# A change to a kernel

A Trainium2 kernel in Tile. Each change is traced through the code before it is run; then its result is given, and at the end why.

## The inputs

From the reference program:

~~~python
D_MODEL = 1024
BATCH = 1
SEQ = 1024
DEPTH = 1
PLE_DIM = 256
GLA_HEADS = 4
GLA_DK = D_MODEL // 2 // GLA_HEADS
GLA_DV = D_MODEL // GLA_HEADS
GLA_GATE_RANK = 16
GLA_GATE_TEMP = 16.0
GLA_CHUNK = 64
DSA_HEADS = 16
DSA_HEAD_DIM = D_MODEL // DSA_HEADS
DSA_LATENT = 128
IDX_HEADS = 8
IDX_DIM = 64
TOPK_MAX = 256
Q_BLOCK = 128
D_FF = 2816
CONV_W = 3
LN_EPS = 1e-5
DEEPNORM_ALPHA = (2.0 * DEPTH) ** 0.25
DEEPNORM_BETA = (8.0 * DEPTH) ** -0.25
SPLIT_SIZES = (
    GLA_HEADS * GLA_DK,
    GLA_HEADS * GLA_DK,
    GLA_HEADS * GLA_DV,
    GLA_HEADS * GLA_DV,
    GLA_GATE_RANK,
    DSA_HEADS * DSA_LATENT,
    DSA_LATENT,
    IDX_HEADS * IDX_DIM,
    IDX_DIM,
    IDX_HEADS,
    2 * D_MODEL,
)
IN_COLS = sum(SPLIT_SIZES)
kernel_name = 'hybrid_gla_dsa_convffn_block'
_first_inputs = setup_inputs
_narrow_inputs = setup_inputs
~~~

The reference program's inputs, by name, type and shape:

~~~text
x: float32 [1, 1024, 1024]
p: float32 [1, 1, 1024, 256]
w_in: float32 [1, 1024, 7896]
w_gla_gate_up: float32 [1, 16, 512]
b_gla_gate: float32 [1, 512]
g_gla_norm: float32 [1, 1024]
w_gla_proj: float32 [1, 1024, 1024]
g_ckv_norm: float32 [1, 128]
w_uv: float32 [1, 16, 128, 64]
w_dsa_proj: float32 [1, 1024, 1024]
w_out: float32 [1, 1024, 1024]
ln1_g: float32 [1, 1024]
ln1_b: float32 [1, 1024]
w_up: float32 [1, 1024, 5632]
conv_w: float32 [1, 3, 5632]
conv_b: float32 [1, 5632]
w_down: float32 [1, 2816, 1024]
ln2_g: float32 [1, 1024]
ln2_b: float32 [1, 1024]
w_ple: float32 [1, 256, 1024]
w_ple_gate: float32 [1, 1024, 1024]
ln3_g: float32 [1, 1024]
ln3_b: float32 [1, 1024]
~~~

## The kernel

This version passes the check below. Parts that the changes do not touch are left out, as marked.

~~~python
from contextlib import ExitStack
import concourse.bass as bass
import concourse.tile as tile
from concourse import mybir
from concourse.masks import make_identity
from concourse._compat import with_exitstack
F32 = mybir.dt.float32
F32R = mybir.dt.float32r
F16 = mybir.dt.float16
BF16 = mybir.dt.bfloat16
AF = mybir.ActivationFunctionType
ALU = mybir.AluOpType
PSUM = bass.MemoryType.PSUM
DRAM = bass.MemoryType.DRAM
P = 128
L = 1024
D = 1024
NT = L // P
KT = D // P
HALF = 512
GH, DK, DV, RANK = 4, 128, 256, 16
DH, DC, DHD = 16, 128, 64
IH, ID = 8, 64
TOPK = 256
PLE = 256
FF = 2816
NF = FF // P
EPS = 1e-5
ALPHA = 2.0 ** 0.25
C_GQ, C_GK, C_GV, C_GR, C_GA = 0, 512, 1024, 2048, 3072
C_DQ, C_CKV, C_IQ, C_IK, C_IW, C_GATE = 3088, 5136, 5264, 5776, 5840, 5848
NEG = -3.0e38
TAKEN = -3.4e38
@with_exitstack
def hybrid_block(ctx: ExitStack, tc: tile.TileContext, x, p, w_in, w_gate_up, b_gate, g_gla, w_gla,
# ... lines 36 to 38 left out
    V, S, G, T = nc.vector, nc.scalar, nc.gpsimd, nc.tensor
    tap = tap or (lambda name, ap: None)
    x, p, out = x[0], p[0, 0], out[0]
    def kview(w):
        return w.rearrange("(kt p) c -> p kt c", p=P)
    win_v, wgla_v, wdsa_v, wout_v = (kview(w[0]) for w in (w_in, w_gla, w_dsa, w_out))
    wup_v, wdown_v, wpg_v = (kview(w[0]) for w in (w_up, w_down, w_ple_gate))
    def pool(name, bufs=1, space=bass.MemoryType.SB, stack=ctx, **kw):
        return stack.enter_context(tc.tile_pool(name=name, bufs=bufs, space=space, reuse_waits="tile", **kw))
    cp = pool("const")
    wp = pool("wstream")
    apool = pool("acta", 4)
    dp = ctx.enter_context(tc.tile_pool(name="scratch", bufs=1, space=DRAM))
    PS = {}
    def psum_banks(stack, tag, **kw):
        for name, bufs in kw.items():
            PS[name] = pool(f"ps_{tag}_{name}", bufs, PSUM, stack)
    ident = cp.tile([P, P], F32, name="ident")
    make_identity(nc, ident)
    mhalf = cp.tile([P, 16], F32, name="mhalf")
    G.memset(mhalf, -0.5)
    ones1 = cp.tile([P, 1], F32, name="ones1")
    G.memset(ones1, 1.0)
    early = cp.tile([P, 1], F32, name="early")
    S.activation(early, ones1, AF.Copy)
    uid = [0]
    with tc.tile_pool(name="ps_warm", bufs=1, space=PSUM, reuse_waits="tile") as wps:
        warm = wps.tile([P, P], F32, name="warm")
        for _ in range(16):
            T.transpose(warm, ident, ident)
    def turn_tile(dst, src):
        T.transpose(dst, src, ident)
    def nm(s):
        uid[0] += 1
        return f"{s}_{uid[0]}"
    def bank(kind="mm", shape=(P, HALF)):
        return PS[kind].tile(list(shape), F32, name=nm(kind), tag=kind)
    def hi_of(dst, src, eng, scale=1.0):
        if eng == "A":
            S.activation(dst, src, AF.Copy, scale=scale)
        else:
            (V if eng == "V" else G).tensor_scalar(dst, src, scale, 0.0, ALU.mult, ALU.add)
    def lo_of(dst, src, hi, eng):
        (G if eng == "G" else V).tensor_tensor(out=dst, in0=src, in1=hi.bitcast(F32), op=ALU.subtract)
    def split(hi, lo, src, eh="A", el="V"):
        hi_of(hi, src, eh)
        lo_of(lo, src, hi, el)
    WX = {"more": None, "n": 0}
    def wparts():
        if WX["more"] is None:
            return wp, 4
        WX["n"] += 1
        return (wp, 4) if WX["n"] % 6 in (1, 2, 3, 4) else (WX["more"], 2)
    def wload(view, kt0, nkt, cols, eh="A", el="G", after=None):
        n = sum(b - a for a, b in cols)
        per, sub = 1024 // n, 512 // n
        out_ = []
        for k0 in range(0, nkt, per):
            nk = min(per, nkt - k0)
            raw = wp.tile([P, 1024], F32, name=nm("wr"), tag="wr", bufs=2)
            rv = raw[:, :nk * n].rearrange("p (k c) -> p k c", k=nk)
            o = 0
            with ExitStack() if after is None else tc.issue_after(after.ins):
                for a, b in cols:
                    nc.sync.dma_start(rv[:, :, o:o + b - a], view[:, kt0 + k0:kt0 + k0 + nk, a:b])
                    o += b - a
            for s0 in range(0, nk, sub):
                ns = min(sub, nk - s0)
                pl, nb = wparts()
                hi = pl.tile([P, 512], F32R, name=nm("wh"), tag="wh", bufs=nb)
                lo = pl.tile([P, 512], F32R, name=nm("wl"), tag="wl", bufs=nb)
                split(hi[:, :ns * n], lo[:, :ns * n], raw[:, s0 * n:(s0 + ns) * n], eh, el[len(out_) % len(el)])
                out_.append((hi[:, :ns * n].rearrange("p (k c) -> p k c", k=ns),
                             lo[:, :ns * n].rearrange("p (k c) -> p k c", k=ns), k0 + s0))
        return out_
    def each_k(units):
        for wh, wl, k0 in units:
            for k in range(wh.shape[1]):
                yield wh[:, k], wl[:, k], k0 + k
    def big(pl, tag):
        return [(pl.tile([P, KT, HALF], F32R, name=nm(tag + "h"), tag=tag),
                 pl.tile([P, KT, HALF], F32R, name=nm(tag + "l"), tag=tag)) for _ in range(2)]
    def mm(ps, l, r, start, stop):
        T.matmul(ps, lhsT=l, rhs=r, start=start, stop=stop)
    def mm3(ps, l, r, start, stop):
        mm(ps, l[0], r[0], start, False)
        mm(ps, l[0], r[1], False, False)
        mm(ps, l[1], r[0], False, stop)
    def fm_half(units, src, h, ps):
        for wh, wl, k in each_k(units):
            mm3(ps, (wh, wl), (src[h][0][:, k], src[h][1][:, k]), k == 0, k == KT - 1)
    def tok(src, t):
        h, l = src[t // 4]
        s = slice((t % 4) * P, (t % 4 + 1) * P)
        return h[:, :, s], l[:, :, s]
    def tm_tile(units, lhs, ps, nk=KT):
        for wh, wl, k in each_k(units):
            mm3(ps, (lhs[0][:, k], lhs[1][:, k]), (wh, wl), k == 0, k == nk - 1)
    def rsqrt_of(dst, src, scale, eps, n):
        G.tensor_scalar(dst, src, scale, eps, ALU.mult, ALU.add)
        G.tensor_tensor(out=dst, in0=dst, in1=mhalf[:, :n], op=ALU.pow)
    def quad(a):
        return a.rearrange("p (a b) -> p a b", b=P)
    def transpose_in(dst, t, src):
        h, l = tok(dst, t)
        for g in range(2):
            pt = bank("pt", (P, 4, P))
            for k in range(4):
                c = (g * 4 + k) * P
                turn_tile(pt[:, k], src[:, c:c + P])
            split(h[:, g * 4:g * 4 + 4], l[:, g * 4:g * 4 + 4], pt)
    def bcast_row(pl, vec, n, name, **kw):
        t = pl.tile([P, n], F32, name=name, **kw)
        nc.sync.dma_start(t, vec.unsqueeze(0).to_broadcast([P, n]))
        return t
    def merge(*streams):
        order = []
        for i, st in enumerate(streams):
            st, a, b = st if isinstance(st, tuple) else (st, 0.0, 1.0)
            for j, f in enumerate(st):
                order.append((a + (b - a) * (j + 0.5) / len(st), i, j, f))
        for _, _, _, f in sorted(order, key=lambda o: o[:3]):
            f()
    d_tg = [dp.tile([P, L], F32, name=f"d_tg{j}") for j in range(16)]
    d_oa = [dp.tile([P, L], F32, name=f"d_oa{j}") for j in range(8)]
    d_ob = [dp.tile([P, L], F32, name=f"d_ob{j}") for j in range(8)]
    d_ma = [dp.tile([P, L], F32, name=f"d_ma{j}") for j in range(8)]
    def load_fm_steps(dst, pl, tag, src, g):
        def one(k):
            def f():
                if k == 0:
                    dst.append(tuple(pl.tile([P, KT, HALF], F32R, name=nm(tag + x), tag=tag) for x in "hl"))
                raw = wp.tile([P, 1024], F32, name=nm("wr"), tag="wr", bufs=2)
                for i in range(2):
                    nc.sync.dma_start(raw[:, i * HALF:(i + 1) * HALF], src[k + i][:, g * HALF:(g + 1) * HALF])
                rv = raw.rearrange("p (k c) -> p k c", k=2)
                split(dst[-1][0][:, k:k + 2], dst[-1][1][:, k:k + 2], rv, "A", "VG"[k // 2 % 2])
            return f
        return [one(k) for k in range(0, KT, 2)]
    def load_fm(pl, tag, src):
        dst = []
        for g in range(2):
            for f in load_fm_steps(dst, pl, tag, src, g):
                f()
        return dst
    oa = []
    def ya_steps(j, g):
        st = {}
        def part(k0):
            def f():
                if k0 == 0:
                    if True:
                        ya_weights(j)
                    st["ps"] = bank()
                    st["tg"] = YA["pool"].tile([P, L], F32, name=nm("ya"), tag=YA["tag"], bufs=YA["bufs"])[:, :HALF]
                    nc.sync.dma_start(st["tg"], d_tg[j][:, g * HALF:(g + 1) * HALF])
                for wh, wl, k in each_k(YW[j]):
                    if k0 <= k < k0 + 2:
                        mm3(st["ps"], (wh, wl), (oa[g][0][:, k], oa[g][1][:, k]), k == 0, k == KT - 1)
                if k0 == KT - 2:
                    V.scalar_tensor_tensor(st["tg"], st["tg"], 1.0, st["ps"], ALU.add, ALU.mult)
                    nc.sync.dma_start(d_ma[j][:, g * HALF:(g + 1) * HALF], st["tg"])
            return f
        return [part(k0) for k0 in range(0, KT, 2)]
    YW, YA = {}, {}
    def ya_weights(j):
        if j not in YW:
            YW[j] = wload(wgla_v, 0, KT, [(j * P, (j + 1) * P)], "A", "G")
    ya_order = [(0, 0), (1, 0), (2, 0), (0, 1), (1, 1), (2, 1)] + [(j, g) for j in range(3, 8) for g in range(2)]
    yas = ExitStack()
    xT = big(apool, "A")
    with ExitStack() as mix:
        mp = pool("mix", stack=mix)
        cTh = mp.tile([P, L], F32R, name="cTh")
        cTl = mp.tile([P, L], F32R, name="cTl")
        sp = mix.enter_context(ExitStack())
        scp = pool("score", stack=sp)
        score = [scp.tile([P, (t + 1) * P], F32, name=f"score{t}") for t in range(NT)]
        seg1 = mix.enter_context(ExitStack())
        psum_banks(seg1, "a", mm=4, pt=2, sm=2)
        WX["more"] = pool("wmore", stack=seg1)
        LATE_GATES = 4
        gatep = pool("gates", 2, stack=seg1)
        gaS = gatep.tile([64 + RANK, L], F32R, name="gaS", bufs=1)
        wgS = gatep.tile([64 + RANK, GH * DK], F32R, name="wgS", bufs=1)
        reset = gatep.tile([P, HALF // 2], F32, name="reset", bufs=1)
        G.memset(reset, 1.0)
        G.memset(reset.rearrange("p (c k) -> p c k", k=64)[:, :, 0:1], 0.0)
        for q in (gaS, wgS):
            for c in range(0, q.shape[1], 256):
                hi_of(q[:, c:c + 256], reset[:64 + RANK], "G", 0.0)
        HI1, LO, HI2 = (slice(r, r + RANK) for r in (0, 32, 64))
        def gate_half(j, g, w, place):
            st = {}
            def part(k0):
                def f():
                    if k0 == 0:
                        w[j] = w.get(j) or wload(win_v, 0, KT, [(C_GATE + j * P, C_GATE + (j + 1) * P)], "G", "G")
                        st["ps"] = bank()
                    for wh, wl, k in each_k(w[j]):
                        if k0 <= k < k0 + 2:
                            mm3(st["ps"], (wh, wl), (xT[g][0][:, k], xT[g][1][:, k]), k == 0, k == KT - 1)
                    if k0 == KT - 2:
                        tg = place()
                        S.activation(tg, st["ps"], AF.Tanh, scale=0.5)
                        nc.sync.dma_start(d_tg[j][:, g * HALF:(g + 1) * HALF], tg)
                return f
            return [part(k0) for k0 in range(0, KT, 2)]
        def gates(lo, hi, halves=(0, 1)):
            w = {}
            return [f for j in range(lo, hi) for g in halves
                    for f in gate_half(j, g, w, lambda: gatep.tile([P, HALF], F32, name=nm("tg"), tag="tg"))]
        def run(steps):
            for f in steps:
                f()
        with ExitStack() as c1:
            ip = pool("idx", stack=c1)
            xp = pool("xin", 3, stack=c1)
            misc_cols = [(C_CKV, C_CKV + DC), (C_GA, C_GA + RANK), (C_IW, C_IW + IH), (C_IK, C_IK + ID)]
            NM = DC + RANK + IH + ID
            ms = ip.tile([P, NT, NM + ID], F32, name="ms")
            ssq = ip.tile([P, NT], F32, name="ssq")
            sqj = ip.tile([P, DC], F32, name="sqj")
            mu = None
            for t in range(NT):
                xt = xp.tile([P, D], F32, name=nm("xt"), tag="xt", bufs=2)
                for c in ((0, HALF), (HALF, D)) if t == 0 else ((0, D),):
                    nc.sync.dma_start(xt[:, c[0]:c[1]], x[t * P:(t + 1) * P, c[0]:c[1]])
                transpose_in(xT, t, xt)
                if mu is None:
                    mu = wload(win_v, 0, KT, misc_cols, "A", "V")
            for t in range(NT):
                ps = bank("sm")
# ... lines 272 to 276 left out
            iw = ip.tile([P, NT, IH], F32, name="iw")
            V.tensor_scalar(iw, ms[:, :, DC + RANK:DC + RANK + IH], IH ** -0.5 * ID ** -0.5, 0.0,
                            ALU.mult, ALU.add)
            rms = ip.tile([P, NT], F32, name="rms")
            rsqrt_of(rms, ssq, 1.0 / DC, EPS, NT)
            ikh = ip.tile([P, L], F32R, name="ikh")
            ikl = ip.tile([P, L], F32R, name="ikl")
            for g in range(2):
                s = slice(g * HALF, (g + 1) * HALF)
                pt = bank("pt", (P, 4, P))
                for k in range(4):
                    turn_tile(pt[:, k], ms[:, g * 4 + k, NM - ID:])
                split(quad(ikh[:, s]), quad(ikl[:, s]), pt)
            iqs = ip.tile([P, IH, L], F32R, name="iqs")
            for j in range(4):
                un = wload(win_v, 0, KT, [(C_IQ + j * P, C_IQ + (j + 1) * P)], "A", "G")
                for g in range(2):
                    s = slice(g * HALF, (g + 1) * HALF)
# ... lines 295 to 299 left out
                    hi = xp.tile([P, HALF], F32R, name=nm("xh"), tag="xh", bufs=2)
                    S.activation(hi[ID:], ps[ID:], AF.Copy)
                    V.tensor_copy(iqs[:ID, 2 * j + 1, s], hi[ID:].bitcast(F32))
                    V.tensor_tensor(out=iqs[ID:, 2 * j + 1, s], in0=ps[ID:], in1=hi[ID:].bitcast(F32),
                                    op=ALU.subtract)
            for t in range(NT):
                V.scalar_tensor_tensor(ms[:, t, :DC], ms[:, t, :DC], rms[:, t:t + 1], gck, ALU.mult, ALU.mult)
            for g in range(2):
                s = slice(g * HALF, (g + 1) * HALF)
                pt = bank("pt", (P, 4, P))
                for k in range(4):
                    turn_tile(pt[:, k], ms[:, g * 4 + k, :DC])
                split(quad(cTh[:, s]), quad(cTl[:, s]), pt)
                pt = bank("pt", (P, 4, P))
                for k in range(4):
# ... lines 315 to 319 left out
            def score_step(t, h):
                W = (t + 1) * P
# ... lines 322 to 324 left out
                def f():
                    q = iqs[:, h, t * P:(t + 1) * P]
                    for c in range(nch):
                        s = slice(c * cw, (c + 1) * cw)
                        ps = bank("sm" if (t + h) % 2 else "pt")
                        mm(ps[:, :cw], q, ikh[:, s], True, False)
                        mm(ps[:, :cw], q[:ID], ikl[:ID, s], False, True)
                        rl = xp.tile([P, HALF], F32, name=nm("rl"), tag="rl")
                        S.activation(rl[:, :cw], ps[:, :cw], AF.Relu)
                        if h == 0:
                            V.tensor_scalar(sc[:, s], rl[:, :cw], iw[:, t, h:h + 1], 0.0, ALU.mult, ALU.add)
                        else:
                            V.scalar_tensor_tensor(sc[:, s], rl[:, :cw], iw[:, t, h:h + 1], sc[:, s],
                                                   ALU.mult, ALU.add)
                    if h == IH - 1:
                        G.affine_select(sc[:, t * P:], sc[:, t * P:], pattern=[[-1, P]], compare_op=ALU.is_ge,
                                        fill=NEG, base=0, channel_multiplier=1)
                        tap(f"score{t}", sc)
                return f
            raw = wp.tile([P, 1024], F32, name=nm("wr"), tag="wr", bufs=2)
            for r in (HI1, LO, HI2):
                nc.sync.dma_start(raw[r, :GH * DK], w_gate_up[0])
                hi_of(wgS[r], raw[r, :GH * DK], "A")
            lo_of(wgS[HI2], raw[HI2, :GH * DK], wgS[HI2], "G")
            bg = gatep.tile([P, GH], F32, name="bg", bufs=1)
            nc.sync.dma_start(bg, b_gate[0].rearrange("(h p) -> p h", p=P))
            merge([score_step(t, h) for t in range(NT - 1, 1, -1) for h in range(IH)], gates(0, 8))
            for t in range(2):
                G.memset(score[t], 0.0)
                G.affine_select(score[t][:, t * P:], score[t][:, t * P:], pattern=[[-1, P]],
                                compare_op=ALU.is_ge, fill=NEG, base=0, channel_multiplier=1)
        with ExitStack() as c2:
            hp = pool("gla", stack=c2)
            at = [hp.tile([P, 4, P], F32, name=f"at{i}") for i in range(2)]
# ... lines 359 to 361 left out
            def c64(a):
                return a.rearrange("p (c k) -> p c k", k=64)
            def tck(a):
                return a.rearrange("p (t c k) -> p t c k", c=2, k=64)
            def decay(h):
                z = hp.tile([P, L], F32, name=nm("z"), tag="z")
                b = hp.tile([P, L], F32, name=nm("b"), tag="b")
                for g in range(2):
                    s = slice(g * HALF, (g + 1) * HALF)
                    ps = bank()
                    mm(ps, wgS[:, h * DK:(h + 1) * DK], gaS[:, s], True, True)
                    S.activation(z[:, s], ps, AF.Identity, bias=bg[:, h:h + 1])
                V.scalar_tensor_tensor(b, z, -1.0, z, ALU.mult, ALU.min)
                S.activation(b, b, AF.Exp)
                S.activation(b, b, AF.Ln, bias=ones1)
                V.scalar_tensor_tensor(z, z, 0.0, b, ALU.min, ALU.subtract)
                for g in range(4):
                    s = slice(g * HALF // 2, (g + 1) * HALF // 2)
                    V.tensor_tensor_scan(b[:, s], reset, z[:, s], 0.0, ALU.mult, ALU.add)
                tap(f"bcum{h}", b)
                dec = hp.tile([P, NT, 2], F32, name=nm("dec"), tag="dec", bufs=2)
                S.activation(dec, tck(b)[:, :, :, 63], AF.Exp, scale=I16)
                dec2 = hp.tile([P, NT], F32, name=nm("dec2"), tag="dec2", bufs=2)
                V.tensor_tensor(out=dec2, in0=dec[:, :, 0], in1=dec[:, :, 1], op=ALU.mult)
                e1 = hp.tile([P, L], F32, name=nm("E"), tag="E", bufs=2)
                S.activation(e1, b, AF.Exp, scale=I16)
                e2 = hp.tile([P, L], F32, name=nm("E"), tag="E", bufs=2)
                S.activation(e2, b, AF.Exp, scale=-I16)
                G.tensor_tensor(out=c64(z), in0=c64(b)[:, :, 63:64].to_broadcast([P, 16, 64]), in1=c64(b),
                                op=ALU.subtract)
                S.activation(b, z, AF.Exp, scale=I16)
                return dec, dec2, e1, e2, b
            def project(h, dec, e1, e2, e3):
                qx, kx, v, sg = [], [], [], []
                uq = wload(win_v, 0, KT, [(C_GQ + h * DK, C_GQ + (h + 1) * DK)], "G", "G")
                for g in range(2):
                    s = slice(g * HALF, (g + 1) * HALF)
                    ps = bank()
                    fm_half(uq, xT, g, ps)
                    q = hp.tile([P, 4, 3, 64], F32, name=nm("qx"), tag="qx", bufs=3)
# ... lines 402 to 404 left out
                    G.tensor_tensor(out=q[:, :, 1], in0=q[:, :, 2],
                                    in1=dec[:, g * 4:g * 4 + 4, 0:1].to_broadcast([P, 4, 64]), op=ALU.mult)
                    qx.append(q)
                uk = wload(win_v, 0, KT, [(C_GK + h * DK, C_GK + (h + 1) * DK)], "G", "G")
                for g in range(2):
                    s = slice(g * HALF, (g + 1) * HALF)
                    ps = bank()
                    fm_half(uk, xT, g, ps)
                    k = hp.tile([P, 4, 5, 64], F32, name=nm("kx"), tag="kx", bufs=3)
# ... lines 414 to 417 left out
                    G.tensor_tensor(out=k[:, :, 3], in0=k[:, :, 1],
                                    in1=dec[:, g * 4:g * 4 + 4, 1:2].to_broadcast([P, 4, 64]), op=ALU.mult)
                    kx.append(k)
                un = wload(win_v, 0, KT, [(C_GV + h * DV, C_GV + (h + 1) * DV)], "G", "G")
                for g in range(2):
                    vt = hp.tile([P, 4, DV], F32, name=nm("v"), tag="v", bufs=3)
                    for i2 in range(2):
# ... lines 425 to 427 left out
                        S.activation(vt[:, i2 * 2:i2 * 2 + 2], ps, AF.Copy)
                    v.append(vt)
                gg = hp.tile([P, DV], F32, name=nm("gg"), tag="gg")
                nc.sync.dma_start(gg, g_gla[0, h * DV:(h + 1) * DV].unsqueeze(0).to_broadcast([P, DV]))
                G.tensor_scalar(gg, gg, 0.5, 0.0, ALU.mult, ALU.add)
                un = wload(win_v, 0, KT, [(C_GR + h * DV, C_GR + (h + 1) * DV)], "G", "G")
                for g in range(2):
                    st = hp.tile([P, 4, DV], F32, name=nm("sg"), tag="sg", bufs=2)
                    for i2 in range(2):
                        ps = bank(shape=(P, 2, DV))
                        for i in range(2):
                            tm_tile(un, tok(xT, g * 4 + i2 * 2 + i), ps[:, i])
                        sl = st[:, i2 * 2:i2 * 2 + 2]
                        S.activation(sl, ps, AF.Tanh, scale=0.5)
                        V.scalar_tensor_tensor(sl, sl, 1.0, ps, ALU.add, ALU.mult)
                        G.tensor_tensor(out=sl, in0=sl, in1=gg.unsqueeze(1).to_broadcast([P, 2, DV]), op=ALU.mult)
                    sg.append(st)
                return qx, kx, v, sg
            def flat(a):
                return a.rearrange("p a b -> p (a b)")
            def core(h, dec2, qx, kx, v, sg):
                ssq = hp.tile([P, NT], F32, name=nm("gssq"), tag="gssq", bufs=2)
                rst = hp.tile([P, NT], F32, name=nm("grst"), tag="grst", bufs=2)
                prev = None
                for g in range(2):
                    pa = bank("sm", (P, 4, P))
                    for i in range(4):
                        mm(pa[:64, i, :64], kx[g][:, i, 0], qx[g][:, i, 0], True, True)
                        mm(pa[:, i, 64:], flat(kx[g][:, i, 1:3]), qx[g][:, i, 2], True, True)
                    a = at[g]
                    V.tensor_copy(a[:64, :, :64], pa[:64, :, :64])
                    S.activation(a[:, :, 64:], pa[:, :, 64:], AF.Copy)
                    G.affine_select(a[:64, :, :64], a[:64, :, :64], pattern=[[0, 4], [1, 64]],
                                    compare_op=ALU.is_ge, fill=0.0, base=0, channel_multiplier=-1)
                    G.affine_select(a[:, :, 64:], a[:, :, 64:], pattern=[[0, 4], [1, 64]],
                                    compare_op=ALU.is_ge, fill=0.0, base=64, channel_multiplier=-1)
                    pk = bank("pt", (P, 4, P))
                    for i in range(4):
                        turn_tile(pk[:, i], flat(kx[g][:, i, 3:5]))
                    kt = hp.tile([P, 4, P], F32, name=nm("kt"), tag="kt", bufs=1)
                    S.activation(kt, pk, AF.Copy)
                    for i2 in range(2):
                        po = bank("sm", (P, 2, DV))
                        for i in range(2):
                            t = g * 4 + i2 * 2 + i
                            ti = i2 * 2 + i
                            mm(po[:, i], a[:, ti], v[g][:, ti], True, prev is None)
                            if prev is not None:
                                mm(po[:, i], flat(qx[g][:, ti, 0:2]), prev, False, True)
                            if t < NT - 1:
                                pv = bank("pt")
                                mm(pv[:, :DV], kt[:, ti], v[g][:, ti], True, True)
                                st = hp.tile([P, DV], F32, name=nm("st"), tag="st", bufs=2)
                                if prev is None:
                                    V.tensor_copy(st, pv[:, :DV])
                                else:
                                    V.scalar_tensor_tensor(st, prev, dec2[:, t:t + 1], pv[:, :DV],
                                                           ALU.mult, ALU.add)
                                prev = st
                        t0 = g * 4 + i2 * 2
                        of = hp.tile([P, 2, DV], F32, name=nm("of"), tag="of", bufs=2)
                        for i in range(2):
                            S.activation(of[:, i], po[:, i], AF.Square, accum_out=ssq[:, t0 + i:t0 + i + 1])
                        rsqrt_of(rst[:, t0:t0 + 2], ssq[:, t0:t0 + 2], 1.0 / DV, EPS, 2)
                        for i in range(2):
                            V.scalar_tensor_tensor(of[:, i], po[:, i], rst[:, t0 + i:t0 + i + 1],
                                                   sg[g][:, i2 * 2 + i], ALU.mult, ALU.mult)
                        pt = bank("pt", (P, 2, 2, P))
                        for i in range(2):
                            for vh in range(2):
                                turn_tile(pt[:, vh, i], of[:, i, vh * P:(vh + 1) * P])
                        oT = of
                        S.activation(oT.rearrange("p a (b c) -> p a b c", b=2), pt, AF.Copy)
                        for vh in range(2):
                            nc.sync.dma_start(d_oa[h * 2 + vh][:, t0 * P:(t0 + 2) * P], oT[:, vh])
            dec, dec2, e1, e2, e3 = decay(0)
            run(gates(8, 12))
            for h in range(GH):
                pr = project(h, dec, e1, e2, e3)
                d2 = dec2
                if h + 1 < GH:
                    dec, dec2, e1, e2, e3 = decay(h + 1)
                core(h, d2, *pr)
            run(gates(12, 16 - LATE_GATES) + gates(16 - LATE_GATES, 16, (0,)))
        kp = pool("mask", stack=mix, side="right")
        mask = [kp.tile([P, (t + 1) * P], BF16, name=f"mask{t}") for t in range(NT)]
        for t in range(2):
            V.tensor_copy(mask[t], score[t])
        for pair in ((7, 6), (5, 4), (3, 2)):
            for r in range(TOPK // 8):
                for i, t in enumerate(pair):
                    m8 = mp.tile([P, 8], F32, name=nm("m8"), tag=f"m8_{i}", bufs=1)
                    V.max(m8, score[t])
                    V.match_replace(score[t], m8, score[t], TAKEN)
        for t in range(2, NT):
            V.tensor_scalar(mask[t], score[t], TAKEN, NEG, ALU.not_equal, ALU.mult)
# ... lines 524 to 527 left out
        with ExitStack() as c3:
            psum_banks(c3, "b", mm=6, av=2)
            tp = pool("dsa", stack=c3)
            YA.update(pool=tp, tag="pb", bufs=3)
            SC = DC ** -0.5
            PSC = 2.0 ** 15
            U, Q, QW, O, PB, AV = {}, {}, {}, {}, {}, {}
            turned = [None]
            def up_weights(j):
                def f():
                    raw, uvh, uvl = (tp.tile([P, 4 * DHD], F32R if i else F32, name=nm("uv"), tag=f"uv{i}")
                                     for i in range(3))
                    nc.sync.dma_start(raw.rearrange("p (h d) -> p h d", h=4),
                                      w_uv[0, 4 * j:4 * j + 4].rearrange("h c d -> c h d"))
                    split(uvh, uvl, raw, "G", "G")
                    U[j] = [uvh, uvl]
                return f
            def up_value_steps(j):
                def one(s2):
                    def f():
                        ps = bank(shape=(P, 2, 256))
                        for i in range(2):
                            s = slice((s2 * 2 + i) * P, (s2 * 2 + i + 1) * P)
                            mm3(ps[:, i], (cTh[:, s], cTl[:, s]), U[j][:2], True, True)
                        pv = ps.rearrange("p a (h d) -> p (a h) d", h=4)
                        ut = tp.tile([P, 2, 4, 2, DHD], F32R, name=nm("u"), tag="u", bufs=5)
                        U[j].append(ut)
                        u = ut.rearrange("p a h x d -> p (a h) x d")
                        split(u[:, :, 0], u[:, :, 1], pv)
                    return f
                return [one(s2) for s2 in range(4)]
            def proj_weights(h):
                def f():
                    QW[h] = wload(win_v, 0, KT, [(C_DQ + h * DC, C_DQ + (h + 1) * DC)], "G", "G", turned[0])
                return f
            def proj_steps(h, g):
                st = {}
                def part(k0):
                    def f():
                        if k0 == 0:
                            Q[h, g] = tuple(tp.tile([P, HALF], F32R, name=nm("q"), tag=f"q{i}", bufs=2)
                                            for i in range(2))
                            st["ps"] = bank()
                        for wh, wl, k in each_k(QW[h]):
                            if k0 <= k < k0 + 2:
                                mm3(st["ps"], (wh, wl), (xT[g][0][:, k], xT[g][1][:, k]), k == 0, k == KT - 1)
                        if k0 == KT - 2:
                            split(*Q[h, g], st["ps"])
                    return f
                return [part(k) for k in range(0, KT, 2)]
            def logit_steps(h, r):
                def one(i):
                    def f():
                        if i == 0:
                            PB[h, r] = tp.tile([P, 2 * r + 2, 2, 2, P], F16, name=nm("pt"), tag=f"pt{r}")
                        t, g = 2 * r + i, r // 2
                        W = (t + 1) * P
                        nch = 1 if W <= HALF else 2
                        cw = W // nch
                        qs = slice((t - g * 4) * P, (t - g * 4 + 1) * P)
                        pb = tp.tile([P, L], F32, name=nm("pb"), tag="pb", bufs=3)
                        mx = tp.tile([P, 4], F32, name=nm("mx"), tag="mx", bufs=6)
                        for c in range(nch):
                            s = slice(c * cw, (c + 1) * cw)
                            ps = bank()
                            mm3(ps[:, :cw], (Q[h, g][0][:, qs], Q[h, g][1][:, qs]), (cTh[:, s], cTl[:, s]), True, True)
                            V.tensor_tensor_reduce(out=pb[:, s], in0=ps[:, :cw], in1=mask[t][:, s], scale=-SC,
                                                   scalar=-NEG if c == 0 else mx[:, c - 1:c],
                                                   op0=ALU.add, op1=ALU.min, accum_out=mx[:, c:c + 1])
                        S.activation(pb[:, :W], pb[:, :W], AF.Exp, bias=mx[:, nch - 1:nch], scale=-1.0,
                                     accum_out=mx[:, 3:4])
                        V.tensor_scalar(mx[:, 3:4], mx[:, 3:4], 1.0 / PSC, 0.0, ALU.mult, ALU.add)
                        V.reciprocal(mx[:, 3:4], mx[:, 3:4])
                        ab = tp.tile([P, NT, 2, P], F16, name=nm("ab"), tag="ab", bufs=4)
                        S.activation(ab[:, :t + 1, 0], quad(pb[:, :W]), AF.Copy, scale=mx[:, 3:4])
                        V.scalar_tensor_tensor(ab[:, :t + 1, 1], quad(pb[:, :W]), mx[:, 3:4], ab[:, :t + 1, 0],
                                               ALU.mult, ALU.subtract)
                        turned[0] = nc.sync.dma_start(PB[h, r][:, :t + 1, :, i].rearrange("p s x q -> p (s x) q"),
                                                      ab[:, :t + 1].rearrange("p s x k -> p (s x k)"), transpose=True)
                    return f
                return [one(i) for i in range(2)]
            CV = ["G", "VG", "GVG", "VGGG"]
            def value_steps(h, r):
                pieces = {}
                def conv(p):
                    def f():
                        src = PB[h, r]
                        tt = pieces[p] = tp.tile([P, 2, 2, 2, P], F32R, name=nm("tt"), tag="tt", bufs=3)
                        e = CV[r][p]
                        if p < r:
                            hi_of(tt, src[:, 2 * p:2 * p + 2], e)
                        else:
                            hi_of(tt[:, 0], src[:, 2 * p], e)
                            hi_of(tt[:, 1, :, 1], src[:, 2 * p + 1, :, 1], e)
                    return f
                def add(p):
                    def f():
                        if p == 0 and r % 2 == 0:
                            AV[h, r // 2] = bank("av", (P, 4, P))
                        tt = pieces.pop(p)
                        u = U[h // 4][2 + p]
                        for j in range(2):
                            i0 = 1 if p == r and j == 1 else 0
                            av = AV[h, r // 2][:, 2 * (r % 2) + i0:2 * (r % 2) + 2]
                            uj = u[:, j, h % 4].rearrange("p x d -> p (x d)")
                            first, last = p == 0 and j == 0, p == r and j == 1
                            if not first:
                                mm(av[:DHD], uj[:, :DHD], tt[:, j, 1, i0:], False, False)
                            mm(av, uj, tt[:, j, 0, i0:], first, last)
                            if first:
                                mm(av[:DHD], uj[:, :DHD], tt[:, j, 1, i0:], False, False)
                    return f
                def done():
                    rows = slice(DHD * (h % 2), DHD * (h % 2) + DHD)
                    g = r // 2
                    flat_o = tp.tile([P, HALF], F32, name=nm("obs"), tag="obs", bufs=2)[rows]
                    o = quad(flat_o)
                    av = AV.pop((h, g))
                    S.activation(o, av[DHD:], AF.Copy, scale=1.0 / PSC)
                    V.scalar_tensor_tensor(o, av[:DHD], 1.0 / PSC, o, ALU.mult, ALU.add)
                    O[h, g] = flat_o
                steps = []
                for p in range(r + 2):
                    if p <= r:
                        steps.append(conv(p))
                    if p >= 1:
                        steps.append(add(p - 1))
                return steps + [done] * (r % 2)
            def out_step(h, g):
                def f():
                    rows = slice(DHD * (h % 2), DHD * (h % 2) + DHD)
                    with tc.issue_after(turned[0].ins):
                        nc.sync.dma_start(d_ob[h // 2][rows, g * HALF:(g + 1) * HALF], O.pop((h, g)))
                return f
            LA, LB, VA, VB, LAG, PE_, WL, OL = 0.0, 1.0, 0.0, 1.0, 2, 1.8, 5.9, 2.0
            plan = []
            for j in range(4):
                plan.append(([up_weights(j)], 16 * j - 2.0, 16 * j - 2.0))
                plan.append((up_value_steps(j), 16 * j - 1.9 * (j == 0) + 0.7 * (j > 0), 16 * j + 0.0 * (j == 0) + 3.0 * (j > 0)))
            for h in range(DH):
                plan.append(([proj_weights(h)], 4 * h - WL, 4 * h - WL))
                for g in range(2):
                    plan.append((proj_steps(h, g), 4 * h - 2 + 2 * g, 4 * h - 2 + 2 * g + PE_))
                for r in range(4):
                    i = 4 * h + r
                    plan.append((logit_steps(h, r), i + LA, i + LB))
                    plan.append((value_steps(h, r), i + LAG + VA, i + LAG + VB))
                    if r % 2:
                        plan.append(([out_step(h, r // 2)], i + LAG + OL, i + LAG + OL))
            plan.append((load_fm_steps(oa, apool, "A", d_oa, 0), 60.0, 65.0))
            for n in range(LATE_GATES):
                j, w = 16 - LATE_GATES + n, {}
                steps = gate_half(j, 1, w, lambda: tp.tile([P, L], F32, name=nm("tg"), tag="pb", bufs=3)[:, :HALF])
                plan.append((steps, 62 + n, 63 + n))
            merge(*plan)
    WX.update(more=pool("wmore"), n=0)
    bpool = pool("actb", 4)
    seg3 = ExitStack()
    psum_banks(seg3, "c", mm=6, pt=2)
    YA.update(pool=pool("ya", stack=yas), tag="ya", bufs=2)
    for j in range(2):
        ya_weights(j)
    for f in load_fm_steps(oa, apool, "A", d_oa, 1):
        f()
    for jg in ya_order:
        for f in ya_steps(*jg):
            f()
    yas.close()
    with ExitStack() as c1:
        gp = pool("mixg", 2, stack=c1)
        ob = load_fm(bpool, "B", d_ob)
        mT = big(apool, "A")
        for j in range(8):
            tg = gp.tile([P, L], F32, name=nm("tg"), tag="tg")
            nc.sync.dma_start(tg, d_tg[8 + j])
            ma = gp.tile([P, L], F32, name=nm("ma"), tag="ma")
            nc.sync.dma_start(ma, d_ma[j])
            un = wload(wdsa_v, 0, KT, [(j * P, (j + 1) * P)])
            for g in range(2):
                s = slice(g * HALF, (g + 1) * HALF)
                ps = bank()
                fm_half(un, ob, g, ps)
                V.scalar_tensor_tensor(tg[:, s], tg[:, s], 1.0, ps, ALU.add, ALU.mult)
                V.tensor_tensor(out=ma[:, s], in0=ma[:, s], in1=tg[:, s], op=ALU.add)
                hi_of(mT[g][0][:, j], ma[:, s], "A", 0.5)
                V.scalar_tensor_tensor(mT[g][1][:, j], ma[:, s], 0.5, mT[g][0][:, j].bitcast(F32),
                                       ALU.mult, ALU.subtract)
    rp = pool("resid")
    res = rp.tile([P, NT, D], F32, name="res")
    stats = rp.tile([P, NT, 4, 6], F32, name="stats")
    for t in range(NT):
        nc.sync.dma_start(res[:, t], x[t * P:(t + 1) * P, :])
    def load_gb(pl, g, b):
        return [bcast_row(pl, vec[0], D, nm("gb")) for vec in (g, b)]
    def layer_norm(t, nseg, gb, eps, spread=False, cuts=1):
        r = res[:, t]
        mv = rp.tile([P, 4], F32, name=nm("lnmv"), tag="lnmv", bufs=4)
# ... lines 725 to 737 left out
    def tm_phase(groups, weights, matmuls, combine, finish, extra=None):
        late = []
        for gi, (toks, n, per) in enumerate(groups):
            nseg = 1024 // n
            for cb in range(nseg):
# ... lines 743 to 752 left out
                while late:
                    finish(*late.pop(0))
            late = [(t, nseg) for t in toks]
            if extra is not None:
                extra[gi]()
        while late:
            finish(*late.pop(0))
    FOURS = [(range(4), 256, 2), (range(4, 8), 256, 1)]
    x1T = big(bpool, "B")
    with ExitStack() as c1:
        lp = pool("ln1", stack=c1)
        gb1 = load_gb(lp, ln1_g, ln1_b)
        def fin1(t, nseg):
            layer_norm(t, nseg, gb1, EPS, t in (1, 3, 4, 5))
            tap(f"x1_{t}", res[:, t])
            transpose_in(x1T, t, res[:, t])
        tm_phase(FOURS, lambda c, *e: wload(wout_v, 0, KT, [c], *e),
                 lambda un, t, ps: tm_tile(un, tok(mT, t), ps),
                 lambda ps, rv, *_: V.scalar_tensor_tensor(rv, rv, ALPHA, ps, ALU.mult, ALU.add), fin1)
    seg3.close()
    sizes = [4, 4, 4, 4, 4, 2]
    chunks = [(sum(sizes[:i]), sum(sizes[:i + 1])) for i in range(len(sizes))]
    def down_tile(act, un, t, ps, nk):
        s = slice(t * P, (t + 1) * P)
        for wh, wl, k in each_k(un):
            mm3(ps, (act[0][:, k, s], act[1][:, k, s]), (wh, wl), k == 0, k == nk - 1)
    def add_down(ci, rv, ps):
        if ci == 0:
            V.scalar_tensor_tensor(rv, rv, ALPHA, ps, ALU.mult, ALU.add)
        else:
            V.tensor_tensor(out=rv, in0=rv, in1=ps, op=ALU.add)
    with ExitStack() as c1:
        psum_banks(c1, "d", up=2, mm=2, pt=2)
        fp = pool("ffwork", stack=c1)
        cw = fp.tile([P, 3, 2 * NF], F32, name="cw")
        cbias = fp.tile([P, 2 * NF], F32, name="cbias")
        for i in range(3):
            nc.sync.dma_start(cw[:, i], conv_w[0, i].rearrange("(f p) -> p f", p=P))
        nc.sync.dma_start(cbias, conv_b[0].rearrange("(f p) -> p f", p=P))
        def conv(f, halves=False):
            un = wload(wup_v, 0, KT, [(f * P, (f + 1) * P)])
            if halves:
                ps = [bank() for _ in range(2)]
            else:
# ... lines 797 to 800 left out
            c = fp.tile([P, L], F32, name=nm("cv"), tag="cv", bufs=3)
            def taps(a, b, pss, p0):
                S.activation(c[:, a:b], pss[:, a - p0:b - p0], AF.Identity, bias=cbias[:, f:f + 1],
                             scale=cw[:, 2, f:f + 1])
                for d in (1, 2):
                    a0 = max(a, p0 + d)
                    V.scalar_tensor_tensor(c[:, a0:b], pss[:, a0 - d - p0:b - d - p0], cw[:, 2 - d, f:f + 1],
                                           c[:, a0:b], ALU.mult, ALU.add)
            if halves:
                for g in range(2):
                    taps(g * HALF, (g + 1) * HALF, ps[g], g * HALF)
# ... lines 812 to 817 left out
        def down_block(ci, act, cb):
            f0, f1 = chunks[ci]
            cols = (cb * HALF, cb * HALF + HALF)
            un = wload(wdown_v, f0, f1 - f0, [cols])
            for t in range(NT):
                ps = bank()
                down_tile(act, un, t, ps, f1 - f0)
                add_down(ci, res[:, t, cols[0]:cols[1]], ps)
        prev = None
        for ci, (f0, f1) in enumerate(chunks):
            if f1 - f0 == 4:
                act = tuple(apool.tile([P, 4, L], F32R, name=nm("act"), tag="A") for _ in range(2))
            else:
                pair = apool.tile([P, 2, 2, L], F32R, name=nm("act"), tag="A")
# ... lines 832 to 848 left out
    with ExitStack() as c1:
        lp = pool("ln2", stack=c1)
        gb2 = load_gb(lp, ln2_g, ln2_b)
        PL = {}
        def ple_prep():
            pT = PL["p"] = apool.tile([P, 2, 2, L], F32R, name="pT", tag="A")
            for g in range(2):
                raw = lp.tile([P, 1024], F32, name=nm("pr"), tag="pr")
                pin = raw.rearrange("p (t c) -> p t c", t=4)
                nc.sync.dma_start(pin, p[g * HALF:(g + 1) * HALF].rearrange("(t p) c -> p t c", p=P))
                for k in range(2):
                    pt = bank("pt", (P, 4, P))
                    for i in range(4):
                        turn_tile(pt[:, i], pin[:, i, k * P:(k + 1) * P])
                    s = slice(g * HALF, (g + 1) * HALF)
                    split(quad(pT[:, 0, k, s]), quad(pT[:, 1, k, s]), pt)
        def ple_weights():
            wpl = PL["w"] = apool.tile([P, 2, 2, D], F32R, name="wpl", tag="A")
            for k in range(2):
                raw = (lp if k == 0 else wp).tile([P, 1024], F32, name=nm("wr"), tag="wr" if k else "pr", bufs=1 + k)
                nc.sync.dma_start(raw, w_ple[0, k * P:(k + 1) * P, :])
                split(wpl[:, 0, k], wpl[:, 1, k], raw, "A", "VG"[k])
        def fin2(t, nseg):
            layer_norm(t, nseg, gb2, EPS, t % 2 == 1)
            tap(f"x2_{t}", res[:, t])
            transpose_in(x2T, t, res[:, t])
        def last_down(un, t, ps):
            c = slice(t * P, (t + 1) * P)
            for wh, wl, k in each_k(un):
                a = last2[k // 4]
                mm3(ps, (a[0][:, k % 4, c], a[1][:, k % 4, c]), (wh, wl), k == 0, k == f1 - f0 - 1)
        tm_phase(FOURS, lambda c, *e: wload(wdown_v, f0, f1 - f0, [c], *e), last_down,
                 lambda ps, rv, *_: add_down(1, rv, ps), fin2, (ple_prep, ple_weights))
    with ExitStack() as c1:
        lp = pool("ln3", stack=c1)
        gb3 = load_gb(lp, ln3_g, ln3_b)
        thb = apool.tile([P, 8, HALF], F32, name="thb", tag="A")
        pT, wpl = PL["p"], PL["w"]
        slot = [0]
        def ple_combine(ps, rv, t, per, cols):
            n = cols[1] - cols[0]
            pw = bank(shape=(P, per, n))
# ... lines 891 to 900 left out
        def fin3(t, nseg):
            for a, b in layer_norm(t, nseg, gb3, 4.0 * EPS, cuts=1 + (t == NT - 1)):
                nc.sync.dma_start(out[t * P:(t + 1) * P, a:b], res[:, t, a:b])
# ... lines 904 to 906 left out
_INS = ['x', 'p', 'w_in', 'w_gla_gate_up', 'b_gla_gate', 'g_gla_norm', 'w_gla_proj', 'g_ckv_norm', 'w_uv',
        'w_dsa_proj', 'w_out', 'ln1_g', 'ln1_b', 'w_up', 'conv_w', 'conv_b', 'w_down', 'ln2_g', 'ln2_b',
        'w_ple', 'w_ple_gate', 'ln3_g', 'ln3_b']
_OUTS = [((1, 1024, 1024), 'float32')]
def kernel(**inputs):
# ... lines 912 to 918 left out
    for name in _INS:
        a = _np.ascontiguousarray(inputs[name])
        arrays[f"in_{name}_dram"] = a
        args.append(nc.dram_tensor(f"in_{name}_dram", a.shape, _mybir.dt.from_np(a.dtype), kind="ExternalInput").ap())
    for i, (shape, dtype) in enumerate(_OUTS):
        dt = _mybir.dt.from_np(_np.dtype(dtype))
        args.append(nc.dram_tensor(f"out_{i}_dram", shape, dt, kind="ExternalOutput").ap())
# ... lines 926 to 931 left out
~~~

## The check

Each version is built for the chip and then run in the instruction-level simulator with its race detector on. The run must end, and the outputs must be finite and agree with the reference within bounds. A version can fail by a data race, a semaphore race, a deadlock, NaN or inf, wrong values, a read of memory that it has not written, or a refusal by the build. The simulator fills memory that was never written with NaN and refuses most reads of bytes that still belong to an earlier tile. Tile gives a tile its slot at its first write; tiles of one tag take their slots in the order in which the code first writes them, while other ready work may be reordered; a deadlock over slots is found when the kernel is built.

## Change 1, to the kernel above

~~~diff
--- before.py
+++ after.py
@@ -217,7 +217,7 @@
         seg1 = mix.enter_context(ExitStack())
         psum_banks(seg1, "a", mm=4, pt=2, sm=2)
         WX["more"] = pool("wmore", stack=seg1)
-        LATE_GATES = 4
+        LATE_GATES = 2
         gatep = pool("gates", 2, stack=seg1)
         gaS = gatep.tile([64 + RANK, L], F32R, name="gaS", bufs=1)
         wgS = gatep.tile([64 + RANK, GH * DK], F32R, name="wgS", bufs=1)
@@ -678,17 +678,16 @@
             for n in range(LATE_GATES):
                 j, w = 16 - LATE_GATES + n, {}
                 steps = gate_half(j, 1, w, lambda: tp.tile([P, L], F32, name=nm("tg"), tag="pb", bufs=3)[:, :HALF])
-                plan.append((steps, 62 + n, 63 + n))
+                plan.append((steps, 62 + 4.0 * n / LATE_GATES, 62 + 4.0 * (n + 1) / LATE_GATES))
+            for j in range(2):
+                plan.append(([lambda j=j: ya_weights(j)], 65.0 + j / 2, 65.0 + j / 2))
+            plan.append((load_fm_steps(oa, apool, "A", d_oa, 1), 66.0, 66.5))
             merge(*plan)
     WX.update(more=pool("wmore"), n=0)
     bpool = pool("actb", 4)
     seg3 = ExitStack()
     psum_banks(seg3, "c", mm=6, pt=2)
     YA.update(pool=pool("ya", stack=yas), tag="ya", bufs=2)
-    for j in range(2):
-        ya_weights(j)
-    for f in load_fm_steps(oa, apool, "A", d_oa, 1):
-        f()
     for jg in ya_order:
         for f in ya_steps(*jg):
             f()
~~~

### Trace

1. The hunks.
 - `LATE_GATES = 2`: moves gate rows 12 and 13, half 1, into the earlier `gates(12, 16 - LATE_GATES)`. It touches `d_tg[12..15]`, tag `tg`, and the readers of `xT[1]`.
 - Plan positions of the late gates: n=0 at 62..64, n=1 at 64..66. Touches bank `mm`, tag `pb`, and tags `wr`/`wh`/`wl`.
 - New plan entries `ya_weights(0)` at 65.0 and `ya_weights(1)` at 65.5: tags `wr`, `wh`, `wl`.
 - New plan entry loading `oa[1]` at 66.0..66.5: tag `A`, `wr`, reads `d_oa`.
 - The same two pieces are removed after `WX.update(more=pool("wmore"), n=0)`.

2. Is every gate half still produced? `gates(12, 14)` makes both halves of 12 and 13. `gates(14, 16, (0,))` makes half 0 of 14 and 15. The late loop has j = 14+n, g=1. All of `d_tg[12..15]` is written once, so coverage is complete.

3. Does `oa[1]` take an `A` slot too early? `apool` has 4 slots, all held by `xT`. `oa[0]` replaces the `xT[0]` pair; its last reader is `proj_steps(15, 0)`, 58..59.8, and `oa[0]` starts after 60. `oa[1]` replaces `xT[1]`: readers are `proj_steps(15, 1)` up to 61.8 and the late gates, whose steps fall at 62.25, 62.75, 63.25, 63.75, 64.25, 64.75, 65.25, 65.75. The load steps start at 66.06. Every reader precedes. `oa` is appended in order g=0, g=1, and `d_oa` was written in `core`. Closed by 66.0 > 65.75.

4. Weight slots inside c3. With 128 columns, `per` = 8 and `sub` = 4, so one `wload` makes two units: two `wh` and two `wl` tiles. Lines 524 to 527 are left out. `WX["more"]` was a pool on `seg1`, whose 4+2+2 banks must be gone before c3 opens 6+2, so that pool is not available there; `wparts` with `more` None returns `wp, 4`. Four slots hold two weights. First writes: QW[15] (54.1), gate 14 (62.25), gate 15 (64.25), ya0 (65.0), ya1 (65.5). Gate 15 replaces QW[15], last read before 61.8. ya0 replaces gate 14, last read at 63.75.

5. ya1 replaces gate 15, whose second unit (k 4..7) is still read at 65.75, after ya1's writes in the code. Can it stall for ever? Those matmuls need only gate 15's weights, `xT[1]` and a bank already opened at 64.25; nothing in them needs ya1. They can run as other ready work, then release the slots. A delay, no cycle.

6. After c3 `wp` holds ya0 and ya1 in all four `wh` and `wl` slots. Then `WX.update(more=..., n=0)` sets the counter to zero. Before the change, ya0 took n=1,2 and ya1 n=3,4 (both `wp`), and ya2 n=5,6, which selects `WX["more"]` with 2 slots: six units alive at once. Now ya0 and ya1 consumed no count.

7. The order is `(0, 0), (1, 0), (2, 0), (0, 1), (1, 1), (2, 1)`. Step (2,0) calls `ya_weights(2)`: n=1 and n=2, and `WX["n"] % 6 in (1, 2, 3, 4)` gives `wp`. No `wp` slot is free until ya0 has its last reader, (0,1), or ya1 its last, (1,1). Both come after (2,0) in the code.

8. Could (0,1) run ahead and free ya0, as gate 15 did in step 5? Its operands `oa[1]` and ya0 are ready, and its `ya` tile can take the slot of (1,0). But it opens its own accumulator with `st["ps"] = bank()`, tag `mm`, whose first write is its first matmul. The `mm` tile of (2,0) is earlier in the code, and tiles of one tag are first written in code order. So (0,1)'s first matmul must follow (2,0)'s first matmul.

9. The cycle: (2,0)'s first matmul needs ya2 unit 0; the write of that unit needs a `wp` slot; the slot needs the matmuls of (0,1) or (1,1); those need their `mm` tiles written after (2,0)'s. The six `mm` banks do not help, since order, not count, is what binds. This holds on every schedule.

10. Remaining places: `ya_steps` finds `YW[0]` and `YW[1]` already loaded under the same keys. The late `tg` tiles use `pb` slots as before, after the last logits (63..64 at most) or interleaved with them. No uninitialised read follows from these.

11. Ranking: the slot cycle at `ya_weights(2)` is certain and is found when the kernel is built, before any value is computed. Step 5 only costs time. The forecast is a deadlock over the `wh`/`wl` slots of `wp`, caused by the reset count no longer sending ya2 to `wmore`.

Verdict before the run: it deadlocks (chance of passing: 5 in 100).

### Result

The version deadlocked.

~~~text
DeadlockException: Deadlock detected!
Tile wh_2079_10990 (needed by I-10992, InstActivation from kernel.py::78) is waiting for a slot of tag 'wh' of pool 'wstream' (bufs=4); all of that tag's slots are held by wh_2053_10826, wh_2055_10830, wh_2061_10856, wh_2063_10860.
Tile ya_2088_11057 (needed by I-11058, InstDMACopy from kernel.py::194) is waiting for a slot of tag 'ya' of pool 'ya' (bufs=2); all of that tag's slots are held by ya_2084_10999, ya_2086_11028.
Tile wr_2100_11182 (needed by I-11183, InstDMACopy from kernel.py::103) is waiting for a slot of tag 'wr' of pool 'wstream' (bufs=2); all of that tag's slots are held by wr_2078_10988, wr_2091_11114.
If the tiles on a line above must be live at the same time, raise bufs= for their tag or give some of them another tag.
  line 925, in kernel: with _tile.TileContext(nc, schedule_with_timeline_sim=True) as tc:
~~~

## Trying a fix

Steps 6 to 9 found this fault. `wh_2079_10990` is unit 0 of ya2; the four holders, 2053 to 2063, are the ya0 and ya1 units. The repair counts those four units, so that ya2 draws n=5 and 6 and takes `WX["more"]`.

~~~diff
--- before.py
+++ after.py
@@ -684,5 +684,5 @@
             plan.append((load_fm_steps(oa, apool, "A", d_oa, 1), 66.0, 66.5))
             merge(*plan)
-    WX.update(more=pool("wmore"), n=0)
+    WX.update(more=pool("wmore"), n=4)
     bpool = pool("actb", 4)
     seg3 = ExitStack()
~~~

With n=4, ya2 draws 5 and 6 and lands in the two `wmore` slots, while ya0 and ya1 stay in `wp`. Every later load then picks the same pool as before change 1, and no tile or slot is added. The waits on `ya` and `wr` should go with the `wh` stall. What remains is a race or wrong value in the moved loads, which the build stop could have hidden; every reader of `xT[1]` precedes the `oa[1]` load. Chance of passing: 91 in 100.

The patched version passed the check.

The run confirms that with `n=4` the build finds an order, and that the values and both race checks hold; the patched version was not run on a chip. The patch cures the fault and adds no ordering: both parts of change 1 stay, and nothing is given up. The literal 4 holds only while exactly two such weights are loaded early. No run tested the `LATE_GATES` hunk alone, so it is not proven by itself.

## Why change 1 failed

The deciding rule comes from the check's text: tiles of one tag are first written in code order, and a deadlock over slots is found when the kernel is built. A free `mm` bank therefore cannot let a later accumulator start ahead of one that waits for its weights. That the `mm` order holds (0,1) back is likely: the message does not name that link.

Before change 1, the count protected `ya_order`. Weights 0 and 1 were loaded after the reset and drew n=1 to 4, so weight 2 went to `wmore` and (2,0) could stand ahead of (0,1) and (1,1). Starting the count at 4 restores that.

On a chip. The build stops while the instructions are being ordered, so no program exists and nothing reaches a chip.

The trace in hindsight. Steps 6 to 9 decided the case and hold. The message supports step 5, since no gate tile is among the holders that it lists. It fits step 8 too: (0,1) did get its `ya` tile and yet did not finish. The pass of the patched version bears out steps 6 and 7, because only the starting count differs. It does not show the `mm` link of step 8 by itself. Step 4 rested partly on left-out lines for `WX["more"]` being None in c3; the holders in `wstream` support it.

To carry over. When weight loads move across a point that resets the counter choosing their pool, recount which pool each later load gets, and check that the readers which free its slots can run without that load: a reader may stand later in the code, as in step 5, but it must not open a tile whose first write has to follow one that needs the load.
